# A change to a kernel

A Trainium2 kernel in raw Bass. Each change is traced through the code before it is run; then its result is given, and at the end why.

## The inputs

From the reference program:

~~~python
D_MODEL = 1024
BATCH = 1
SEQ = 256
DEPTH = 2
CHUNK = 64
N_PREV_CHUNKS = 8
BAND = CHUNK * (N_PREV_CHUNKS + 1)
MAX_REL = 128
HEAD_DIM = 64
MIX_WIDTH = D_MODEL
D_SB = MIX_WIDTH // 2
D_CA = MIX_WIDTH - D_SB
H_SB = D_SB // HEAD_DIM
H_CA = D_CA // HEAD_DIM
SB_QBLOCK = 128
D_FF = int(round(8 * D_MODEL / 3 / 256)) * 256
FFN_RESIDUAL = 0.5
ALPHA = (2 * DEPTH) ** 0.25
BETA_INIT = (8 * DEPTH) ** -0.25
LN_EPS = 1e-5
RMS_EPS = 1e-6
kernel_name = "hybrid_stickbreak_chunkattn_macaron_deepnorm"
_drawn_inputs = setup_inputs
def setup_inputs(seed: int = 0) -> dict:
    key = jax.random.key(seed)
    ks = jax.random.split(key, 32)
    f32 = jnp.float32
    L, D, F = DEPTH, D_MODEL, D_FF
    std_d = D ** -0.5
    std_f = F ** -0.5
    def nrm(k, shape, std):
        return jax.random.normal(k, shape, f32) * std
    def gain(k, shape):
        return 1.0 + 0.02 * jax.random.normal(k, shape, f32)
    x = jax.random.normal(ks[0], (BATCH, SEQ, D), f32)
    w_in = jnp.concatenate([
        nrm(ks[1], (L, D, D_SB), std_d),
        nrm(ks[2], (L, D, D_SB), std_d),
        nrm(ks[3], (L, D, D_SB), std_d * BETA_INIT),
        nrm(ks[4], (L, D, D_CA), std_d),
        nrm(ks[5], (L, D, D_CA), std_d),
        nrm(ks[6], (L, D, D_CA), std_d * BETA_INIT),
    ], axis=-1)
    return {
        "x": x,
        "ffn1_w_gate": nrm(ks[7], (L, D, F), std_d),
        "ffn1_w_up": nrm(ks[8], (L, D, F), std_d),
        "ffn1_w_down": nrm(ks[9], (L, F, D), std_f * BETA_INIT),
        "ln1_g": gain(ks[10], (L, D)),
        "ln1_b": 0.02 * jax.random.normal(ks[11], (L, D), f32),
        "w_in": w_in,
        "rel_bias": 0.1 * jax.random.normal(ks[12], (L, H_CA, 2 * MAX_REL + 1), f32),
        "sb_out_g": gain(ks[13], (L, D_SB)),
        "ca_out_g": gain(ks[14], (L, D_CA)),
        "w_out": nrm(ks[15], (L, MIX_WIDTH, D), MIX_WIDTH ** -0.5 * BETA_INIT),
        "ln2_g": gain(ks[16], (L, D)),
        "ln2_b": 0.02 * jax.random.normal(ks[17], (L, D), f32),
        "ffn2_w_gate": nrm(ks[18], (L, D, F), std_d),
        "ffn2_w_up": nrm(ks[19], (L, D, F), std_d),
        "ffn2_w_down": nrm(ks[20], (L, F, D), std_f * BETA_INIT),
        "ln3_g": gain(ks[21], (L, D)),
        "ln3_b": 0.02 * jax.random.normal(ks[22], (L, D), f32),
    }
def setup_inputs(seed=0):
    import zlib
    import numpy as np
    out = dict(_drawn_inputs(seed))
    spreads = {}
    factors = {}
    for name, (base, spread) in spreads.items():
        noise = np.random.default_rng([zlib.crc32(name.encode()), seed]).standard_normal(out[name].shape)
        drawn = base * np.exp(spread * noise) if base else spread * noise
        out[name] = __import__('jax').numpy.asarray(drawn.astype(out[name].dtype))
    for name, factor in factors.items():
        out[name] = (out[name] * factor).astype(out[name].dtype)
    return out
~~~

## The kernel

This version passes the check below. Parts that the changes do not touch are left out, as marked.

~~~python
from contextlib import ExitStack
import numpy as np
import concourse.bass as bass
from concourse import mybir
ALU = mybir.AluOpType
ACT = mybir.ActivationFunctionType
F32 = mybir.dt.float32
F32R = mybir.dt.float32r
AX_X = mybir.AxisListType.X
P = 128
D = 1024
T = 256
DEPTH = 2
F = 2816
# ... lines 15 to 18 left out
KC = D // P
FP = F // (2 * P)
UW = 2048
# ... lines 22 to 26 left out
FFN_UNITS = 3 * FP
WIN_UNITS = 12
WOUT_UNITS = 4
UNITS = 2 * FFN_UNITS + WIN_UNITS + WOUT_UNITS
SLOT_AT = (UW, 2 * UW, 0, 3 * UW)
def at(slot, c=slice(0, UW)):
    return slice(SLOT_AT[slot] + c.start, SLOT_AT[slot] + c.stop)
def seven(k, count=1):
    return slice(512 * k, 512 * (k + count))
SF = FP - 2
WINOGRAD = {1: (0, 0), 2: (6, 2), 3: (4, 1), 4: (5, 6), 5: (1, 3), 6: (2, 5), 7: (3, 4)}
ATT0 = FFN_UNITS
FFN_BASE = (0, FFN_UNITS + WIN_UNITS + WOUT_UNITS)
def unit_slots():
    order = [n % 3 for n in range(FFN_UNITS)]
    order += [a % 3 for a in range(WIN_UNITS)] + [1, 0, 2, 1]
    order += [n % 3 for n in range(FFN_UNITS)]
    seen, before = [0, 0, 0], []
# ... lines 45 to 67 left out
def trunk(nc, x_in, first_in, stream, ln_gb, mix_g, rel_band, out):
    ctx = ExitStack()
    with ctx:
        def sb(name, shape, dt=F32):
            return ctx.enter_context(nc.sbuf_tensor(name, shape, dt))
        def flat(tile):
            return tile[:, :, :].rearrange("p a b -> p (a b)")
        def sem(name):
            return ctx.enter_context(nc.semaphore(name))
        raw = sb("raw", [P, 3, UW])
        w_hi = sb("w_hi", [P, 4 * UW], F32R)
        w_lo = sb("w_lo", [P, 4 * UW], F32R)
        xT = sb("xT", [P, 2, KC, T], F32R)
        xT_hi, xT_lo = xT[:, 0, :, :], xT[:, 1, :, :]
        xn = sb("xn", [P, 2, D])
# ... lines 83 to 105 left out
        gate_sums = flat(soft_t)[:, 1024:2048].rearrange("p (c t) -> p c t", c=2)
# ... lines 107 to 117 left out
        bank = [ctx.enter_context(nc.psum_tensor(f"bank{i}", [P, 512], F32)) for i in range(8)]
# ... lines 119 to 126 left out
        raw_ready = [sem(f"raw_ready{s}") for s in range(3)]
        half_ready = sem("half_ready")
        hi_ready = sem("hi_ready")
        next_first_hi = sem("next_first_hi")
        lo_ready = sem("lo_ready")
        up_lo_first = sem("up_lo_first")
        unit_used = sem("unit_used")
        x_loaded = sem("x_loaded")
# ... lines 135 to 142 left out
        xn_done = sem("xn_done")
# ... lines 144 to 148 left out
        silu_done = sem("silu_done")
        hf_done = sem("hf_done")
# ... lines 151 to 162 left out
        parts_used = sem("parts_used")
        pure_used = sem("pure_used")
        gate_first = sem("gate_first")
        gate_copied = sem("gate_copied")
        gate_summed = sem("gate_summed")
        up_first = sem("up_first")
        up_copied = sem("up_copied")
        up_summed = sem("up_summed")
        hi_part = sem("hi_part")
        lo_part = sem("lo_part")
# ... lines 173 to 216 left out
        mlo_done = sem("mlo_done")
        stored = sem("stored")
        def used(l, rel):
            return l * UNITS + (rel + 4)
        def split(l, rel):
            return l * UNITS + (rel + 4)
        def by_head(tile, heads):
            return tile[:, :].rearrange("p (h s) -> p h s", h=len(heads))
        def it(l, f, j):
            return l * (2 * FP) + (f * FP) + j
# ... lines 227 to 233 stand in the diff
            return l * 3 + p
        def w_in_banks(a):
            return (bank[6], bank[7]) if a % 2 else (bank[0], bank[1])
        def w_in_low(a, c):
            return scratch[:, a % 2, c * T:(c + 1) * T]
        HALVES = [slice(0, UW // 2), slice(UW // 2, UW)]
        CHUNKS = ((0, 1), (1, 2), (2, 3), (3, 4), (4, 6), (6, 8))
        chunk = [flat(qT)[:, 0:768], flat(qT)[:, 768:1536], flat(kT)[:, 0:768], flat(kT)[:, 768:1536],
                 flat(v)[:, 0:1536], flat(band)[:, 0:1536]]
# ... lines 243 to 245 left out
        def x_chunk(q):
            return chunk_part(q, 0).rearrange("p (c t) -> p c t", t=T)
# ... lines 248 to 255 left out
        def _(sp):
            def load(slot, n, back=3):
                sp.wait_ge(lo_ready, n + (4 - back))
                fetch(slot, n)
            def fetch(slot, n):
                if slot == 0:
                    for c, ready in zip(HALVES, (half_ready, raw_ready[0])):
                        sp.dma_start(raw[:, 0, c], stream[n][:, c]).then_inc(ready, 16)
                else:
                    sp.dma_start(raw[:, slot, :], stream[n]).then_inc(raw_ready[slot], 16)
            def ffn_loads(l, f):
# ... lines 267 to 271 left out
                sp.wait_ge(lo_part, 2 * seven_step(l, f, 0) + 1)
# ... lines 273 to 275 left out
                sp.wait_ge(lo_part, 2 * seven_step(l, f, 1) + 1)
                sp.wait_ge(wsum_done, 3 * seven_step(l, f, 1) + 3)
                fetch(1, first + 10)
                with sp.Fori(1, SF - 1) as j:
                    load(0, first + 3 * j + 6)
                    load(2, first + 3 * j + 8)
                    sp.wait_ge(lo_part, 2 * seven_step(l, f, j + 1) + 1)
# ... lines 283 to 288 left out
            for c, ready in zip(HALVES, (g1_half_ready, raw_ready[2])):
                sp.dma_start(raw[:, 2, c], stream[2][:, c]).then_inc(ready, 16)
            sp.sem_inc(lo_ready, 5)
# ... lines 292 to 304 left out
            for tb in range(2):
                for half in range(2):
                    cols = slice(512 * half, 512 * half + 512)
                    sp.wait_ge(xn_done, 4 * (3 * DEPTH) + (2 * tb + half + 1))
                    sp.dma_start(out[tb * P:(tb + 1) * P, cols], xn[:, tb, cols]).then_inc(stored, 16)
            sp.wait_ge(stored, 64)
        @block.gpsimd
        def _(pool):
# ... lines 313 to 326 left out
            nc.gpsimd.memset(head_mean[HD:P, HD:P], 1.0 / HD).then_inc(consts, 1)
            def load_lnp(l, p):
                pool.wait_ge(xn_done, phase(l, p) * 4 + 4)
                pool.dma_start(lnp[:, :, :], ln_gb[phase(l, p)].partition_broadcast(P)).then_inc(lnp_ready, 16)
            def wait_alone(semaphore, value):
                pool.wait_ge(semaphore, value)
                pool.sem_inc(pool_steps, 1)
            def causal(tiles, b, done):
                view = sb_view(tiles, b)[:, :, 0:P]
# ... lines 336 to 346 stand in the diff
                pool.dma_start(band[:, :, :], rel_band[l]).then_inc(att_par, 16)
                wait_alone(att_par, (l + 1) * 32)
                nc.gpsimd.tensor_scalar(mixg[:, :], mixg[:, :], -0.5, None, ALU.mult).then_inc(gain_ready, 1)
                nc.gpsimd.memset(band[0:64, :, 192:256], NEG).then_inc(band_ready, 1)
                load_lnp(l, 1)
                for b in range(7):
                    if b < 6:
                        wait_alone(sp_done, l * 6 + (b + 1))
                        causal(stick_t, b, spm_done)
                    if b > 0:
# ... lines 357 to 362 stand in the diff
            act.sem_inc(unit_used, 3)
            def split_hi(l, rel, slot, filled, into=None, after=None):
                act.wait_ge(raw_ready[slot], loaded(l, slot, filled))
                if slot == 0:
                    act.wait_ge(half_ready, loaded(l, slot, filled))
                act.wait_ge(unit_used, used(l, rel - 3 if after is None else after))
                nc.scalar.activation(w_hi[:, at(slot if into is None else into)], raw[:, slot, :],
                                     ACT.Copy).then_inc(hi_ready, 1)
            def split_pure_hi():
                nc.scalar.activation(w_hi[:, at(1, seven(0, 3))], raw[:, 1, 512:2048], ACT.Copy).then_inc(hi_part, 1)
            def split_differences_hi(l, f, j):
                act.wait_ge(wsum_done, 3 * seven_step(l, f, j) + 1)
                nc.scalar.activation(w_hi[:, at(1, seven(3, 2))], wsum[:, 0:1024], ACT.Copy).then_inc(hi_part, 1)
            def split_last_parts_hi(l, f, j):
                act.wait_ge(wsum_done, 3 * seven_step(l, f, j) + 3)
                nc.scalar.activation(w_hi[:, at(1, seven(5, 2))], wsum[:, 1024:2048], ACT.Copy).then_inc(hi_ready, 1)
            def split_second_hi(l, filled, after, into):
                act.wait_ge(raw_ready[1], loaded(l, 1, filled))
                act.wait_ge(unit_used, used(l, after))
                for c, done in zip(HALVES, (first_hi, hi_ready)):
                    nc.scalar.activation(w_hi[:, at(into, c)], raw[:, 1, c], ACT.Copy).then_inc(done, 1)
# ... lines 384 to 418 left out
            def ffn(l, f):
                base = FFN_BASE[f]
                first = FILLED[base:base + 3]
                def silu(j, rel):
                    act.wait_ge(unit_used, used(l, base + rel))
                    nc.scalar.activation(sg, bank[0][:, :], ACT.Silu).then_inc(silu_done, 1)
                def silu_rows(r, tb, done):
                    act.wait_ge(*((unit_used, used(l, base + 1)) if tb else (row_done, r + 1)))
                    c = slice(tb * 256, tb * 256 + 256)
                    gate = slice(0, 256) if f else slice(256, 512)
                    nc.scalar.activation(sg[:, c], bank[4 + tb][:, gate], ACT.Silu).then_inc(done, 1)
# ... lines 430 to 432 left out
                def first_unit_hi():
                    act.wait_ge(raw_ready[1], loaded(l, 1, first[1] + 1))
                    act.wait_ge(unit_used, used(l, base + 1))
                    split_pure_hi()
                r = phase(l, 2 * f) - 1
                if r < 0:
                    for half, c in enumerate(HALVES):
                        act.wait_ge((g1_half_ready, raw_ready[2])[half], 16)
                        nc.scalar.activation(w_hi[:, at(2, c)], raw[:, 2, c],
                                             ACT.Copy).then_inc((first_hi, hi_ready)[half], 1)
                    silu(0, 0)
                    for half, c in enumerate(HALVES):
                        act.wait_ge((half_ready, raw_ready[0])[half], 16)
                        nc.scalar.activation(w_hi[:, at(0, c)], raw[:, 0, c],
                                             ACT.Copy).then_inc((first_hi, hi_ready)[half], 1)
# ... lines 448 to 451 left out
                else:
# ... lines 453 to 458 left out
                    nc.scalar.activation(h_pair, bank[6][:, :].rearrange("p (c b t) -> p c b t", c=2, b=2),
                                         ACT.Copy).then_inc(hf_done, 1)
# ... lines 461 to 469 left out
                def copy_gate(j, c):
                    act.wait_ge(*((unit_used, used(l, base + 3 * j + 2)) if c else
                                  (gate_first, wide_gate(l, f, j) + 1)))
                    nc.scalar.activation(gate_sums[:, c, :], bank[0][:, :], ACT.Copy).then_inc(gate_copied, 1)
                def silu_sums(j):
                    act.wait_ge(hf_done, it(l, f, j) + 1)
                    act.wait_ge(gate_summed, wide_gate(l, f, j) + 1)
                    nc.scalar.activation(sg.rearrange("p (c t) -> p c t", c=2), gate_sums[:, :, 0:T],
                                         ACT.Silu).then_inc(silu_done, 1)
                def copy_up(j, c):
                    act.wait_ge(*((unit_used, used(l, base + 3 * j)) if c else
                                  (up_first, (2 * l + f) * (SF - 1) + j - 1)))
                    nc.scalar.activation(ez[:, c, :], bank[0][:, :], ACT.Copy).then_inc(up_copied, 1)
                def next_gate(j):
                    split_hi(l, base + 3 * j + 5, 2, first[2] + 1 + j)
                def next_pure(j):
                    act.wait_ge(raw_ready[1], loaded(l, 1, first[1] + 1 + j))
                    act.wait_ge(pure_used, (2 * l + f) * (SF - 1) + j)
                    split_pure_hi()
                def differences(j):
                    act.wait_ge(parts_used, (2 * l + f) * (SF - 1) + j)
                    split_differences_hi(l, f, j)
                def up_hi(j):
                    split_hi(l, base + 3 * j, 0, first[0] + j)
                def last_of_h_and_parts(j):
                    act.wait_ge(unit_used, used(l, base + 3 * j + 1))
                    high_h(j)
                    split_last_parts_hi(l, f, j)
                def step(j, more=True):
                    up_hi(j + 1)
                    differences(j)
                    copy_gate(j, 0)
                    last_of_h_and_parts(j)
                    copy_gate(j, 1)
                    next_gate(j)
                    silu_sums(j)
                    copy_up(j + 1, 0)
                    if more:
                        next_pure(j + 1)
# ... lines 509 to 534 stand in the diff
                    for c, ready, done in zip(HALVES, (half_ready, raw_ready[0]), (next_first_hi, hi_ready)):
                        act.wait_ge(ready, loaded(l, 0, first[0] + FP))
                        nc.scalar.activation(w_hi[:, at(3, c)], raw[:, 0, c], ACT.Copy).then_inc(done, 1)
                act.wait_ge(hf_done, it(l, f, FP - 1) + 1)
                nc.scalar.activation(hl_hi[:, :, :].rearrange("p c (b t) -> p c b t", b=2), h_pair,
                                     ACT.Copy).then_inc(hhi_done, 1)
                if r < 3 * DEPTH - 2:
                    split_second_hi(l, first[1] + FP, base + 3 * SF + 3, 0)
                nc.scalar.preload_act_table_set("natural_log_exp_and_others")
            def evacuate(l, a):
                kind = W_IN[a][0]
                act.wait_ge(unit_used, used(l, ATT0 + a))
                for c, o in enumerate(w_in_banks(a)):
                    nc.scalar.activation(w_in_low(a, c), o[:, T:2 * T], ACT.Copy,
                                         scale=QSCALE if kind == "q" else 1.0).then_inc(w_in_copied, 1)
            def evacuate_v(l, part, tb):
                act.wait_ge(*((unit_used, used(l, ATT0 + 9 + 2 * part)) if tb else (v_block, 2 * l + part + 1)))
                if part == 1 and tb == 1:
                    nc.scalar.activation(v[:, 1, 512:768], bank[1][:, 0:256], ACT.Copy).then_inc(v_last, 1)
                    nc.scalar.activation(v[:, 1, 768:1024], bank[1][:, 256:512], ACT.Copy).then_inc(unit_evac, 1)
                else:
                    nc.scalar.activation(v[:, tb, 512 * part:512 * part + 512], bank[tb][:, :],
# ... lines 557 to 607 left out
            def mixed_hi(l, part, i):
                act.wait_ge(unit_used, used(l, ATT0 + WIN_UNITS - 1))
# ... lines 610 to 612 left out
            def attention(l):
                r = phase(l, 1) - 1
                w_in_hi(l, 2)
                for tb in range(2):
                    act.wait_ge(*((unit_used, used(l, ATT0 + 1)) if tb else (row_done, r + 1)))
# ... lines 618 to 701 left out
        def _(dve):
            def split_lo(l, rel, slot):
                dve.wait_ge(hi_ready, l * UNITS + (rel + 1))
                nc.vector.tensor_tensor(w_lo[:, at(slot)], raw[:, slot, :], w_hi[:, at(slot)].bitcast(F32),
                                        ALU.subtract).then_inc(lo_ready, 1)
            def split_up_lo(l, rel, c):
                cols = slice(c * P, (c + 1) * P)
                dve.wait_ge(hi_ready, l * UNITS + (rel + 1))
                raw_c, hi_c, lo_c = (t.rearrange("p (k d) -> p k d", k=KC)[:, :, cols]
                                     for t in (raw[:, 0, :], w_hi[:, at(0)], w_lo[:, at(0)]))
                nc.vector.tensor_tensor(lo_c, raw_c, hi_c.bitcast(F32),
                                        ALU.subtract).then_inc((up_lo_first, lo_ready)[c], 1)
# ... lines 714 to 740 left out
            def split_differences_lo(l, f, j):
                c = at(1, seven(3, 2))
                dve.wait_ge(hi_part, 2 * seven_step(l, f, j) + 2)
                nc.vector.tensor_tensor(w_lo[:, c], wsum[:, 0:1024], w_hi[:, c].bitcast(F32),
                                        ALU.subtract).then_inc(lo_part, 1)
# ... lines 746 to 770 left out
            def layer_norm(l, p):
# ... lines 772 to 780 left out
                for tb in range(2):
                    n = phase(l, p) * 2 + tb
                    k = [0]
                    def done(ins):
# ... lines 785 to 834 left out
            def gather(l, f, part):
                n = 2 * l + f
                both, three = wsum[:, 0:512], wsum[:, 512:1024]
                def add(tb, half, block, first=False, after=0):
# ... lines 839 to 841 left out
                    nc.vector.scalar_tensor_tensor(out=xn[:, tb, cols], in0=xn[:, tb, cols],
                                                   scalar=ALPHA if first else 1.0, in1=block,
                                                   op0=ALU.mult, op1=ALU.add).then_inc(m_read, 1)
                if part == 0:
                    dve.wait_ge(xn_done, phase(l, 2 * f) * 4 + 4)
# ... lines 847 to 852 left out
                elif part == 2:
                    dve.wait_ge(m_done, n * 4 + 4)
                    nc.vector.tensor_tensor(both, both, M[6][:, :], ALU.add).then_inc(m_read, 1)
                    dve.wait_ge(m_read, n * 8 + 4)
                    nc.vector.tensor_tensor(three, both, M[7][:, :], ALU.add).then_inc(m_read, 1)
# ... lines 858 to 861 left out
            def ffn(l, f):
                base = FFN_BASE[f]
                def gated(j, rel, source, first=False):
                    if not first:
                        dve.wait_ge(hlo_done, it(l, f, j))
                    dve.wait_ge(silu_done, it(l, f, j) + 1)
                    dve.wait_ge(unit_used, used(l, base + rel))
                    four = "p (c b t) -> p c b t"
                    nc.vector.scalar_tensor_tensor(out=h_pair, in0=sg.rearrange(four, c=2, b=2), scalar=0.5,
                                                   in1=source[:, :].rearrange(four, c=2, b=2), op0=ALU.mult,
                                                   op1=ALU.mult).then_inc(hf_done, 1)
                def up_sum(j, c):
                    dve.wait_ge(up_copied, 2 * wide(l, f, j) + c + 1)
                    nc.vector.tensor_tensor(ez[:, c, 0:T], ez[:, c, 0:T], ez[:, c, T:2 * T],
                                            ALU.add).then_inc(up_summed, 1)
                    if c == 0:
                        dve.wait_ge(hlo_done, it(l, f, j))
                        dve.wait_ge(silu_done, it(l, f, j) + 1)
                    dve.wait_ge(up_summed, 2 * ((2 * l + f) * (SF - 1) + j - 2) + c + 1)
# ... lines 881 to 885 left out
                    if c == 1:
                        last.then_inc(hf_done, 1)
                def h_sums(j):
                    dve.wait_ge(hf_done, it(l, f, j) + 1)
                    n = 2 * seven_step(l, f, j)
                    nc.vector.tensor_tensor(hs[:, 2, :], hs[:, 6, :], hs[:, 0, :], ALU.add).then_inc(hsum_step, 1)
                    nc.vector.tensor_tensor(hs[:, 4, :], hs[:, 0, :], hs[:, 1, :], ALU.subtract)
                    dve.wait_ge(hsum_step, n + 1)
                    nc.vector.tensor_tensor(hs[:, 3, :], hs[:, 2, :], hs[:, 1, :], ALU.subtract).then_inc(hsum_step, 1)
                    dve.wait_ge(hsum_step, n + 2)
                    nc.vector.tensor_tensor(hs[:, 5, :], hs[:, 7, :], hs[:, 3, :], ALU.subtract).then_inc(hsum_done, 1)
                def low_h(j):
                    dve.wait_ge(hhi_done, it(l, f, j) + 1)
                    nc.vector.tensor_tensor(h_lo[:, :, :], hs[:, 1:8, :], h_hi[:, :, :].bitcast(F32),
                                            ALU.subtract).then_inc(hlo_done, 1)
                def gated_rows(r, tb):
                    dve.wait_ge(*((silu_done, it(l, f, 0) + 1) if tb else (row_silu, r + 1)))
                    c = slice(tb * 256, tb * 256 + 256)
                    nc.vector.scalar_tensor_tensor(out=row_out[:, c], in0=sg[:, c], scalar=0.5,
                                                   in1=bank[4 + tb][:, slice(256, 512) if f else slice(0, 256)],
                                                   op0=ALU.mult, op1=ALU.mult).then_inc(row_h_done, 1)
                r = 2 * l + f - 1
                if r < 0:
                    for half in range(2):
                        dve.wait_ge(*((hi_ready, 3) if half else (first_hi, FIRST_HI + 1)))
                        split_half_lo(half, 2, 2)
                    gated(0, 1, bank[7], first=True)
                    h_sums(0)
                    for half in range(2):
                        dve.wait_ge(*((hi_ready, 4) if half else (first_hi, FIRST_HI + 2)))
# ... lines 916 to 918 left out
                    low_h(0)
                    split_differences_lo(l, f, 0)
                else:
                    weight_differences(l, f, 0, FILLED[base + 1] + 1)
                    split_lo(l, base + 2, 2)
                    weight_chain(l, f, 0)
                    gated_rows(r, 0)
                    gated_rows(r, 1)
                    split_lo(l, base + 3, 0)
                    h_sums(0)
                    split_pure_lo(l, f, 0)
                    split_differences_lo(l, f, 0)
                    low_h(0)
# ... lines 932 to 938 stand in the diff
                        split_lo(l, base + 3 * j + 5, 2)
                        gated(j + 1, 3 * j + 3, bank[7])
                        weight_sums(l, f, j + 1, FILLED[base + 1] + 2 + j)
                    h_sums(j + 1)
                    split_pure_lo(l, f, j + 1)
# ... lines 944 to 956 stand in the diff
                                            ALU.add).then_inc(gate_summed, 1)
                def low_parts(j):
                    split_up_lo(l, base + 3 * j + 3, 0)
                    split_differences_lo(l, f, j)
                    split_up_lo(l, base + 3 * j + 3, 1)
                    low_h(j)
                    split_last_parts_lo(l, base + 3 * j + 4)
                    gate_sum(j)
                def next_unit(j):
                    weight_sums(l, f, j + 1, FILLED[base + 1] + 2 + j)
                    split_lo(l, base + 3 * j + 5, 2)
                    up_sum(j + 1, 0)
# ... lines 969 to 974 stand in the diff
                    low_parts(j)
                    next_unit(j)
                low_parts(SF - 1)
                split_lo(l, base + 3 * SF + 2, 2)
                gather(l, f, 0)
# ... lines 980 to 992 stand in the diff
                if not last:
                    dve.wait_ge(next_first_hi, 2 * l + f + 1)
                    c = at(3, HALVES[0])
                    nc.vector.tensor_tensor(w_lo[:, c], raw[:, 0, HALVES[0]], w_hi[:, c].bitcast(F32), ALU.subtract)
                gated(FP - 1, 3 * SF + 3, M[1])
                if not last:
                    dve.wait_ge(hi_ready, l * UNITS + (base + FFN_UNITS + 1))
                    c = at(3, HALVES[1])
                    nc.vector.tensor_tensor(w_lo[:, c], raw[:, 0, HALVES[1]], w_hi[:, c].bitcast(F32),
                                            ALU.subtract).then_inc(lo_ready, 1)
                dve.wait_ge(hhi_done, it(l, f, FP - 1) + 1)
                nc.vector.tensor_tensor(hl_lo[:, :, :].rearrange("p c (b t) -> p c b t", b=2), h_pair,
                                        hl_hi[:, :, :].bitcast(F32).rearrange("p c (b t) -> p c b t", b=2),
                                        ALU.subtract).then_inc(hlo_done, 1)
# ... lines 1007 to 1010 left out
            def softplus(l, b):
                dve.wait_ge(lz_done, l * 6 + (b + 1))
                nc.vector.scalar_tensor_tensor(out=sb_view(stick_t, b), in0=by_head(Z[b], SB_BANKS[b][1]),
                                               scalar=0.0, in1=by_head(ez[:, b % 2, :], SB_BANKS[b][1]),
                                               op0=ALU.max, op1=ALU.add).then_inc(sp_done, 1)
            def softplus_lo(l, b):
                heads = SB_BANKS[b][1]
                dve.wait_ge(sp_hi_done, l * 6 + (b + 1))
                nc.vector.tensor_tensor(by_head(SP_LO[SP_AT[b]], heads), sb_view(stick_t, b),
                                        by_head(SP_HI[SP_AT[b]], heads).bitcast(F32),
                                        ALU.subtract).then_inc(sp_lo_done, 1)
            def score_sum(l, b):
# ... lines 1023 to 1026 left out
                nc.vector.tensor_tensor(s, by_head(S[b % 2], heads),
                                        band[:, every_other(heads), T - m:T], ALU.add).then_inc(sa_done, 1)
# ... lines 1029 to 1048 left out
            def square_lo(l, part, i):
                dve.wait_ge(sq_hi_done, l * 4 + (2 * part + i + 1))
                nc.vector.tensor_tensor(SP_LO[i], ez[:, i, :], SP_HI[i].bitcast(F32),
                                        ALU.subtract).then_inc(sq_lo_done, 1)
            def mix_rstd(l, part, i):
# ... lines 1054 to 1058 left out
                nc.vector.scalar_tensor_tensor(out=y2, in0=SS[i][:, :], scalar=RMS_EPS, in1=y2,
                                               op0=ALU.add, op1=ALU.mult).then_inc(newton, 1)
                dve.wait_ge(newton, 2 * g + 1)
                nc.vector.scalar_tensor_tensor(out=y, in0=y2, scalar=-3.0, in1=y,
                                               op0=ALU.add, op1=ALU.mult).then_inc(newton, 1)
# ... lines 1064 to 1072 left out
            def mixed_lo(l, part, i):
                dve.wait_ge(mhi_done, l * 4 + (2 * part + i + 1))
                c = slice(4 * part + 2 * i, 4 * part + 2 * i + 2)
                nc.vector.tensor_tensor(xT_lo[:, c, :], qT[:, c, :], xT_hi[:, c, :].bitcast(F32),
                                        ALU.subtract).then_inc(mlo_done, 1)
# ... lines 1078 to 1170 left out
        def _(pe):
# ... lines 1172 to 1175 left out
            def columns(l, rel, slot, out_bank, halves=(0, 1)):
                pe.wait_ge(lo_ready, split(l, rel))
                for c in halves:
                    for kc in range(KC):
                        w = slice(kc * 256 + c * P, kc * 256 + (c + 1) * P)
                        last = three(out_bank[:, c * T:(c + 1) * T], (w_hi[:, at(slot, w)], w_lo[:, at(slot, w)]),
                                     (xT_hi[:, kc, :], xT_lo[:, kc, :]), kc == 0, kc == KC - 1)
                if halves[-1] == 1:
                    last.then_inc(unit_used, 1)
                return last
            def value_rows(l, part, tb, half):
# ... lines 1187 to 1198 left out
                if half == 1:
                    last.then_inc(*((unit_used, 2) if tb else (v_block, 1)))
# ... lines 1201 to 1221 left out
            def turn_x(tb, count, half):
                pe.wait_ge(xn_done, count * 4 + (2 * tb + half + 1))
# ... lines 1224 to 1228 left out
            def row_products(l, rel, tb, count, turn=None):
# ... lines 1230 to 1232 left out
                def product(x, part, kc, start=False, stop=False):
                    return plain(o, x[:, kc, t], w[part][:, :, kc * 256:(kc + 1) * 256], start, stop)
                pe.wait_ge(hi_ready, l * UNITS + (rel + 2))
# ... lines 1236 to 1239 left out
                pe.wait_ge(lo_ready, split(l, rel + 1))
# ... lines 1241 to 1251 left out
                else:
                    last.then_inc(unit_used, 2)
# ... lines 1254 to 1258 left out
            def first_three(l):
# ... lines 1260 to 1274 left out
                for q, (k0, k1) in enumerate(CHUNKS):
                    pe.wait_ge(x_chunk_hi, q + 1)
                    final = q == len(CHUNKS) - 1
                    for s, into in ((0, bank[0]), (1, bank[7])):
                        pe.wait_ge(*((hi_ready, s + 1) if final else (first_hi, 2 * q + s + 1)))
                        last = all_three(s, into, range(k0, k1), 0 if s else q + 1,
                                         (first_lo, 2 * q + s + 1))
                        if final:
                            last.then_inc(unit_used, 1)
                pe.wait_ge(silu_done, it(l, 0, 0) + 1)
                for half in range(2):
                    pe.wait_ge(*((hi_ready, 3) if half else (first_hi, FIRST_HI + 1)))
                    last = all_three(2, bank[0], range(4 * half, 4 * half + 4), 0,
                                     (lo_ready, split(0, 2)) if half else (first_lo, FIRST_LO + 1))
                last.then_inc(unit_used, 1)
            def fill(count):
                for i in range(count):
                    plain(bank[3][:, 0:P], neg_one, neg_one, start=True, stop=True)
            def plain(o, w, x, start=False, stop=False):
                return nc.tensor.matmul(o, w, x, start=start, stop=stop, skip_group_check=True)
            def wide_half(o, slot, c):
                for kc in range(KC):
                    w = at(slot, slice(kc * 256 + c * P, kc * 256 + (c + 1) * P))
                    if kc % 2 == 0:
                        plain(o[:, :], w_hi[:, w], xT[:, :, kc, :], start=kc == 0)
                        last = plain(o[:, 0:T], w_lo[:, w], xT_hi[:, kc, :])
                    else:
                        plain(o[:, 0:T], w_lo[:, w], xT_hi[:, kc, :])
                        last = plain(o[:, :], w_hi[:, w], xT[:, :, kc, :], stop=kc == KC - 1)
                return last
            def last_used(n, units):
                pe.wait_ge(y_done, n * 4 + 4)
# ... lines 1307 to 1316 stand in the diff
                        pe.wait_ge(up_copied, 2 * wide(l, f, j) + 2)
# ... lines 1318 to 1329 stand in the diff
                        pe.wait_ge(up_copied, 2 * wide(l, f, j + 1) + 1)
                    wide_half(bank[0], 0, c).then_inc(unit_used if c else up_first, 1)
                def product(m, start=False, signal=None, parts=(0, 1, 2)):
                    a, b = WINOGRAD[m]
                    w = at(1, seven(b))
                    h = (h_hi[:, a, :], h_hi[:, a, :], h_lo[:, a, :])
                    d = (w_hi[:, w], w_lo[:, w], w_hi[:, w])
                    for i in parts:
                        last = plain(M[m][:, :], h[i], d[i], start=start and i == 0,
# ... lines 1339 to 1355 stand in the diff
                    up_half(j, 1)
                    product(5, signal=finished, parts=(2,))
                    product(7, signal=m_done if stop else parts_used)
                    pe.wait_ge(lo_ready, split(l, base + 3 * j + 4))
                    product(6, parts=(0,))
                def step_with_gate(j, stop=False):
                    gate_half(j, 0)
                    rest()
                    gate_half(j, 1)
# ... lines 1365 to 1371 stand in the diff
                    pe.wait_ge(row_h_done, 2 * (2 * l + f))
                    for c in range(2):
                        for tb in range(2):
                            q = 2 * c + tb
                            last = nc.tensor.transpose(bank[6][:, q * P:(q + 1) * P],
# ... lines 1377 to 1403 stand in the diff
                pe.wait_ge(lo_ready, split(l, base + FFN_UNITS - 2))
                pe.wait_ge(m_read, (2 * l + f) * 8 + 3)
                hl = [t[:, :, :].rearrange("p c (b t) -> p (c b) t", b=2) for t in (hl_hi, hl_lo)]
                for tb in range(2):
                    for half in range(2):
                        last = pair(1, (h_hi, h_lo), tb, half)
                    if tb == 1:
                        last.then_inc(unit_used, 1)
                    if tb == 0:
                        pe.wait_ge(hlo_done, it(l, f, FP))
                        pe.wait_ge(lo_ready, split(l, base + FFN_UNITS - 1))
# ... lines 1415 to 1420 left out
            def sb_scores(l, b):
# ... lines 1422 to 1427 left out
                for n, h in enumerate(heads):
                    for odd in range(2):
                        last = half_scores(Z[b + odd], odd, n, m, kT[:, h // 2, kb * P:(kb + 1) * P],
                                           qT[:, h // 2, T - m:T])
# ... lines 1432 to 1493 left out
            def w_in(l, a, halves=(0, 1)):
                if a >= 3 and halves[0] == 0:
                    pe.wait_ge(unit_evac, l * WIN_UNITS + (a - 1))
                pe.wait_ge(lo_ready, split(l, ATT0 + a))
                for c in halves:
                    last = wide_half(w_in_banks(a)[c], W_IN_AT[a], c)
                if halves[-1] == 1:
                    last.then_inc(unit_used, 1)
# ... lines 1502 to 1599 left out
def kernel(**inputs):
# ... lines 1601 to 1611 left out
    parts = [x.reshape(T, KC, P).transpose(2, 1, 0)] + [stream[i].reshape(P, KC, 256) for i in range(2)]
    first = np.concatenate([a[:, k0:k1].reshape(P, -1) for k0, k1 in ((0, 1), (1, 2), (2, 3), (3, 4), (4, 6), (6, 8))
                            for a in parts], 1)
# ... lines 1615 to 1629 left out
~~~

## The check

Each version is built for the chip and then run in the instruction-level simulator with its race detector on. The run must end, and the outputs must be finite and agree with the reference within bounds. A version can fail by a data race, a semaphore race, a deadlock, NaN or inf, wrong values, a read of memory that it has not written, or a refusal by the build. The simulator fills memory that was never written with NaN and refuses most reads of bytes that still belong to an earlier tile. The race detector takes semaphore waits and drains, with what follows from them, as order. Queue order serves between TensorE's matmuls and transposes, except in the row-tile case below; on another engine it does not order a compute instruction's write after an earlier compute instruction's read, whatever the distance. It also counts as data races, when nothing orders them, two engines on one PSUM bank and 32-partition quadrant, reads included; two matmuls from different row tiles of one tiling mode into one bank and quadrant; and two Pool instructions in which different Q7 cores both read or both write the same 16 partitions, the cores being counted from each operand's start partition. A wait on an engine's compute instruction covers its earlier compute instructions. Most reads of SBUF or PSUM bytes last written under another tensor's name are refused, padding included.

## Change 1, to the kernel above

~~~diff
--- before.py
+++ after.py
@@ -227,7 +227,7 @@
         def seven_step(l, f, j):
             return (2 * l + f) * SF + j
         def wide_gate(l, f, j):
-            return (2 * l + f) * (SF - 2) + (j - 2)
+            return (2 * l + f) * SF + (j - 1)
         def wide(l, f, j):
             return (2 * l + f) * SF + (j - 1)
         def phase(l, p):
@@ -336,11 +336,22 @@
                 nc.gpsimd.affine_select(out=view, in_=view, compare_op=ALU.is_gt, fill=0.0, base=0,
                                         pattern=[[0, len(SB_BANKS[b][1])], [1, P]],
                                         channel_multiplier=-1).then_inc(done, 1)
+            def first_step(l, f):
+                base = FFN_BASE[f]
+                wait_alone(hi_ready, l * UNITS + (base + 7))
+                wait_alone(lo_ready, split(l, base + 5))
+                raw_c, hi_c, lo_c = (t.rearrange("p (k d) -> p k d", k=KC)[:, :, P:2 * P]
+                                     for t in (raw[:, 0, :], w_hi[:, at(0)], w_lo[:, at(0)]))
+                nc.gpsimd.tensor_tensor(lo_c, raw_c, hi_c.bitcast(F32), ALU.subtract).then_inc(lo_ready, 1)
+                wait_alone(gate_copied, 2 * wide_gate(l, f, 1) + 2)
+                nc.gpsimd.tensor_tensor(gate_sums[:, :, 0:T], gate_sums[:, :, 0:T], gate_sums[:, :, T:2 * T],
+                                        ALU.add).then_inc(gate_summed, 1)
             pool.wait_ge(raw_ready[1], 64)
             pool.dma_start(xn[:, :, :], x_in.rearrange("(b p) d -> p b d", p=P)).then_inc(x_loaded, 16)
             pool.wait_ge(x_loaded, 16)
             pool.sem_inc(xn_done, 4)
             for l in range(DEPTH):
+                first_step(l, 0)
                 wait_alone(lo_ready, split(l, 15))
                 load_lnp(l, 0)
                 pool.dma_start(mixg[:, :], mix_g[l]).then_inc(att_par, 16)
@@ -357,6 +368,7 @@
                         wait_alone(w_done, l * 6 + b)
                         causal(stick_t, b - 1, wm_done)
                 load_lnp(l, 2)
+                first_step(l, 1)
         @block.scalar
         def _(act):
             nc.scalar.preload_act_table(ACT.Silu)
@@ -509,26 +521,19 @@
                     copy_up(j + 1, 1)
                 act.sem_inc(up_copied, 2)
                 next_pure(1)
-                differences(1)
-                up_hi(2)
-                last_of_h_and_parts(1)
-                act.wait_ge(hf_done, it(l, f, 1) + 1)
-                silu(2, 5)
-                next_gate(1)
-                copy_up(2, 0)
-                next_pure(2)
-                copy_up(2, 1)
-                with act.Fori(2, SF - 1) as j:
+                with act.Fori(1, SF - 1) as j:
                     step(j)
                 step(SF - 1, more=False)
                 split_hi(l, base + 3 * SF + 3, 0, first[0] + 1 + SF)
+                copy_gate(SF, 0)
                 act.wait_ge(unit_used, used(l, base + 3 * SF + 1))
                 act.wait_ge(hf_done, it(l, f, SF) + 1)
                 nc.scalar.activation(h_hi[:, 0:4, :].rearrange("p (c b) t -> p c b t", c=2), h_pair,
                                      ACT.Copy).then_inc(hhi_done, 1)
                 split_hi(l, base + 3 * SF + 4, 1, first[1] + 1 + SF)
-                silu(FP - 1, 3 * SF + 2)
+                copy_gate(SF, 1)
                 split_hi(l, base + 3 * SF + 5, 2, first[2] + 1 + SF)
+                silu_sums(SF)
                 if r < 3 * DEPTH - 2:
                     act.wait_ge(half_ready, loaded(l, 0, first[0] + FP))
                     act.wait_ge(unit_used, used(l, base + 3 * SF + 1))
@@ -932,7 +937,7 @@
                 for j in range(1):
                     split_last_parts_lo(l, base + 3 * j + 4)
                     if j == 0 and r < 0:
-                        gated(j + 1, 3 * j + 3, bank[6])
+                        gated(j + 1, 3 * j + 3, bank[7])
                         split_lo(l, base + 3 * j + 5, 2)
                         weight_sums(l, f, j + 1, FILLED[base + 1] + 2 + j)
                     elif j == 0:
@@ -944,13 +949,11 @@
                     if r < 0:
                         low_h(j + 1)
                         split_up_lo(l, base + 3 * j + 6, 0)
-                        split_up_lo(l, base + 3 * j + 6, 1)
                         split_differences_lo(l, f, j + 1)
                     else:
                         split_differences_lo(l, f, j + 1)
+                        split_up_lo(l, base + 3 * j + 6, 0)
                         low_h(j + 1)
-                        split_up_lo(l, base + 3 * j + 6, 0)
-                        split_up_lo(l, base + 3 * j + 6, 1)
                 def gate_sum(j):
                     dve.wait_ge(gate_copied, 2 * wide_gate(l, f, j) + 2)
                     nc.vector.tensor_tensor(gate_sums[:, :, 0:T], gate_sums[:, :, 0:T], gate_sums[:, :, T:2 * T],
@@ -969,6 +972,7 @@
                     split_pure_lo(l, f, j + 1)
                     up_sum(j + 1, 1)
                     h_sums(j + 1)
+                dve.wait_ge(lo_ready, split(l, base + 6))
                 split_last_parts_lo(l, base + 7)
                 next_unit(1)
                 with dve.Fori(2, SF - 1) as j:
@@ -980,13 +984,14 @@
                 up_sum(SF, 0)
                 gather(l, f, 1)
                 up_sum(SF, 1)
+                split_lo(l, base + 3 * SF + 3, 0)
                 gather(l, f, 2)
-                split_lo(l, base + 3 * SF + 3, 0)
                 dve.wait_ge(hhi_done, it(l, f, SF) + 1)
                 nc.vector.tensor_tensor(h_lo[:, 0:4, :].rearrange("p (c b) t -> p c b t", c=2), h_pair,
                                         h_hi[:, 0:4, :].bitcast(F32).rearrange("p (c b) t -> p c b t", c=2),
                                         ALU.subtract).then_inc(hlo_done, 1)
                 gather(l, f, 3)
+                gate_sum(SF)
                 split_lo(l, base + 3 * SF + 4, 1)
                 split_lo(l, base + 3 * SF + 5, 2)
                 last = 2 * l + f == 2 * DEPTH - 1
@@ -1307,10 +1312,6 @@
                 pe.sem_inc(unit_used, units)
             def ffn(l, f, count):
                 base = FFN_BASE[f]
-                def gate(j):
-                    pe.wait_ge(silu_done, it(l, f, j) + 1)
-                    pe.wait_ge(up_copied, 2 * wide(l, f, j) + 2)
-                    columns(l, base + 3 * j + 2, 2, bank[0])
                 def gate_half(j, c):
                     if c == 0:
                         pe.wait_ge(lo_ready, split(l, base + 3 * j + 2))
@@ -1318,12 +1319,9 @@
                     else:
                         pe.wait_ge(gate_copied, 2 * wide_gate(l, f, j) + 1)
                     wide_half(bank[0], 2, c).then_inc(unit_used if c else gate_first, 1)
-                def up_half(j, c, first=False):
+                def up_half(j, c):
                     if c == 0:
-                        if first:
-                            pe.wait_ge(silu_done, it(l, f, j) + 2)
-                        else:
-                            pe.wait_ge(gate_copied, 2 * wide_gate(l, f, j) + 2)
+                        pe.wait_ge(gate_copied, 2 * wide_gate(l, f, j) + 2)
                         pe.wait_ge(up_lo_first, (2 * l + f) * (SF - 1) + j)
                     else:
                         pe.wait_ge(lo_ready, split(l, base + 3 * j + 3))
@@ -1339,17 +1337,19 @@
                                      stop=signal is m_done and i == 2)
                     if signal is not None:
                         last.then_inc(signal, 1)
-                def rest(stop=False):
+                def rest(start=False, stop=False):
                     product(6, signal=m_done if stop else None, parts=(1, 2))
-                    product(4, signal=unit_used)
-                def step(j, stop=False, first=False):
+                    if start:
+                        pe.wait_ge(hf_done, it(l, f, 1) + 1)
+                    product(4, start, unit_used)
+                def step(j, stop=False):
                     n = seven_step(l, f, j)
                     finished = m_done if stop else None
                     pe.wait_ge(hlo_done, it(l, f, j) + 1)
                     pe.wait_ge(lo_part, 2 * n + 1)
                     product(2)
                     product(1, signal=finished)
-                    up_half(j, 0, first)
+                    up_half(j, 0)
                     product(3, signal=None if stop else pure_used)
                     pe.wait_ge(lo_part, 2 * n + 2)
                     product(5, parts=(0, 1))
@@ -1365,7 +1365,7 @@
                     step(j, stop)
                 if count == 0:
                     first_three(l)
-                    u1, order = 6, (2, 1, 3, 5, 7, 4, 6)
+                    pe.wait_ge(hf_done, 1)
                 else:
                     first_pair(l, base, count, 2 if f else 1)
                     columns(l, base + 2, 2, bank[0], (0,))
@@ -1377,27 +1377,29 @@
                                                        row_out[:, tb * 256 + c * P:tb * 256 + (c + 1) * P], ident)
                     last.then_inc(row_turned, 1)
                     columns(l, base + 2, 2, bank[0], (1,))
-                    u1, order = 7, (2, 1, 3, 5, 7, 6, 4)
-                columns(l, base + 3, 0, bank[u1])
+                columns(l, base + 3, 0, bank[7])
                 n = seven_step(l, f, 0)
                 pe.wait_ge(hlo_done, it(l, f, 0) + 1)
-                for i, m in enumerate(order):
-                    if i == 0:
-                        pe.wait_ge(lo_part, 2 * n + 1)
-                    elif i == 3:
-                        pe.wait_ge(lo_part, 2 * n + 2)
-                    elif i == 5:
-                        pe.wait_ge(lo_ready, split(l, base + 4))
-                    elif i == 6:
-                        pe.wait_ge(hf_done, it(l, f, 1) + 1)
-                    product(m, True, {3: pure_used, 7: parts_used, order[6]: unit_used}.get(m))
-                gate(1)
-                step(1, first=True)
+                pe.wait_ge(lo_part, 2 * n + 1)
+                product(2, True)
+                product(1, True)
+                product(3, True, pure_used)
+                pe.wait_ge(lo_part, 2 * n + 2)
+                product(5, True)
+                product(7, True, parts_used)
+                pe.wait_ge(lo_ready, split(l, base + 4))
+                product(6, True, parts=(0,))
+                pe.wait_ge(silu_done, it(l, f, 1) + 1)
+                gate_half(1, 0)
+                rest(start=True)
+                gate_half(1, 1)
+                step(1)
                 with pe.Fori(2, SF - 1) as j:
                     step_with_gate(j)
                 step_with_gate(SF - 1, stop=True)
+                gate_half(SF, 0)
                 rest(stop=True)
-                gate(SF)
+                gate_half(SF, 1)
                 pe.wait_ge(m_read, (2 * l + f) * 8 + 2)
                 columns(l, base + 3 * SF + 3, 0, M[1])
                 pe.wait_ge(hlo_done, it(l, f, FP - 1))
~~~

### Trace

1. Hunks in order.
 - `wide_gate` becomes `(2l+f)*SF + (j-1)`, indexing `gate_first`, `gate_copied` and `gate_summed`.
 - Pool gains `first_step`: the second column half of the lo split of unit `base+6` (`raw` slot 0, `w_hi`/`w_lo` `at(0)`), then the gate sum for j=1. It increments `lo_ready` and `gate_summed`, and is called before the attention work and after `load_lnp(l, 2)`.
 - ScalarE runs `step(1)` in the loop and uses `copy_gate`/`silu_sums` for SF.
 - VectorE: the first `gated(1)` reads `bank[7]`. It drops `split_up_lo(base+6, 1)`, adds a wait on `lo_ready`, moves one `split_lo`, and adds `gate_sum(SF)`.
 - TensorE: `gate` is removed, `gate_half` serves j=1 and SF, `rest(start)` is added, `bank[7]` serves both paths, and `hf_done` is awaited after `first_three`.

2. Counts of the gate semaphores. FP = 2816/256 = 11 and SF = 9. Gates now run for j=1..9, nine per ffn. `gate_copied` gains 18, and `2*wide_gate(0,0,9)+2 = 18`. For (0,1), j=1 the index is 9 and the waits are 19 and 20. `gate_first` and `gate_summed` gain 9 each. The new stride fits.

3. Does the Pool share of `gate_summed` mix with VectorE's? For l=f=0, Pool makes it 1 after `gate_copied` reaches 2. `gate_sum(2)` on VectorE waits for `gate_copied` 4, whose copies ScalarE issues after `silu_sums(1)` has waited for `gate_summed` 1. The two increments are ordered. The same wait keeps `copy_gate(2,0)` from overwriting `gate_sums` under Pool's read.

4. `lo_ready` values with l=f=0. SP gives 5, and `first_three`'s third unit makes 6 = `split(0,2)`. Then come unit 3 → 7, `split_last_parts_lo(base+4)` → 8 and `split_lo(base+5)` → 9. Pool waits for `hi_ready` 7 and `lo_ready` 9, and makes 10. VectorE waits for 10 = `split(0,6)` before `split_last_parts_lo(base+7)` makes 11. No two of VectorE's and Pool's increments of `lo_ready` run unordered, so none of them can meet a wait in another's place.

5. Are Pool's operands legal and ready? All three are SBUF. `w_hi` `at(0)` for unit 6 is complete at `hi_ready` 7. ScalarE's `up_hi(2)` waited for `raw_ready[0]`, `half_ready` and `unit_used` for base+3, so TensorE has finished with the old `w_lo` `at(0)`. Pool's columns P:2P of each 256 are disjoint from VectorE's 0:P. The write is safe.

6. TensorE at the start. `columns(base+3)` now writes `bank[7]`, where `gated(0)` reads unit 1; `pe.wait_ge(hf_done, 1)` puts that write after the read. `product(4, start, unit_used)` follows the wait `hf_done it(l,f,1)+1`, after `gated(1)` has read `bank[7]`. `gate_half(1,0)` into `bank[0]` follows `silu_done it(l,f,1)+1`. Its `up_copied` wait is 2, already given by `act.sem_inc(up_copied, 2)`.

7. Is there a cycle around step 1? TensorE issues gate half 0, product 4 (`unit_used` base+4), gate half 1 (base+5). ScalarE issues `up_hi(2)`, differences, `copy_gate(1,0)`, the last parts (needs base+4), `copy_gate(1,1)` (needs base+5), `next_gate`, `silu_sums(1)`. Pool needs only `hi_ready` 7, `lo_ready` 9 and then `gate_copied` 2. VectorE waits for Pool's first part, which does not depend on the gate. Everything advances.

8. Who may refill `raw` slot 0? In `ffn_loads` SP runs `load(0, first + 3*j + 6)`, which for j=1 is unit 9, and `load` does `sp.wait_ge(lo_ready, n + (4 - back))` = 9+1 = 10. It then DMAs over both halves of `raw[:, 0, :]`. The value 10 used to come from VectorE's second `split_up_lo`. A wait on it therefore covered VectorE's earlier `split_up_lo(l, base+6, 0)`, which reads columns 0:P of every 256 of `raw[:, 0, :]`. Now 10 comes from Pool.

9. Does Pool's increment imply that VectorE's first half has been read? Pool's waits are `hi_ready` 7 (ScalarE) and `lo_ready` 9 (VectorE's `split_lo(base+5)`). In the `r < 0` path VectorE's order is `split_last_parts_lo(4)`, `gated(1)`, `split_lo(5)`, `weight_sums(1)`, `h_sums(1)`, `split_pure_lo(1)`, `low_h(1)`, `split_up_lo(6,0)`. The value 9 is thus given before `split_up_lo(6,0)`, and covers nothing after itself. ScalarE's `up_hi(2)` waited only for loads and `unit_used` base+3, both earlier. First-half completion is signalled on `up_lo_first`, which Pool does not await.

10. Do SP's own other waits cover it? Before the loop SP waits for `lo_part` `2*seven_step(l,f,1)+1` and `wsum_done` `3*seven_step(l,f,1)+3`. These are `split_pure_lo(1)` and the sums of j=1, both ahead of `split_up_lo(6,0)` on VectorE. The first line in the loop is the slot 0 load, and the next `lo_part` wait comes after it. Lines 273 to 275 are left out, but they precede the wait for `split_pure_lo(1)`, so nothing in them is shown to reach VectorE's later read. The DMA of unit 9 into `raw` slot 0 and VectorE's read of unit 6 there have no order between them. The other ffns have the same structure, with `split_up_lo(6,0)` after `split_pure_lo(1)` and `split_differences_lo(1)`.

11. Can any engine property save it? VectorE's later wait on `lo_ready` 10 orders VectorE after Pool, not SP after VectorE. The Trainium skill's overview says that engines run in parallel and synchronize only through semaphores, so the likely earlier finish of VectorE's half is timing, not order.

12. The tail. `copy_gate(SF,0)`, the h copy, `copy_gate(SF,1)` and `silu_sums(SF)` match TensorE's `gate_half(SF,0)`, `rest(stop=True)`, `gate_half(SF,1)`. VectorE's `gate_sum(SF)` waits for 18 copies. ScalarE's `split_hi` of base+3SF+4 comes before `copy_gate(SF,1)` and does not depend on it. The moved `split_lo(base+3SF+3)` keeps the order of `lo_ready` increments. No fault appears there.

13. Weighing. Counts, banks and progress hold, and values would probably be right on a typical schedule. The missing order is in the structure of every ffn: SP's refill of `raw` slot 0 rests on a Pool increment that does not cover VectorE's half read. The forecast is that the race detector reports a data race between the slot 0 load of unit 9 and `split_up_lo(l, base+6, 0)`, first met in layer 0.

Verdict before the run: it fails with a data race (chance of passing: 6 in 100).

### Result

The version deadlocked.

~~~text
DeadlockException: Deadlock detected!
simulate(): machine quiescent with 7 timeline(s) still parked — deadlock:
  Core 0: PL waits for SP, SP waits for PL.
  The program has branches, so an instruction said to be still to come may never run.
  Core 0: PL is stuck at I-580 (DMACopy, kernel.py:350): raw_ready1 (Sem101) is 48 and must be >= 64. SP I-90 (DMACopy, kernel.py:265) adds 16 on each pass of its loop, and SP is stuck in that loop at I-7826; 12 more instructions would add to it.
  Core 0: SP is stuck at I-7826 (FusedRegOps, just before kernel.py:263): lo_ready (Sem106) is 9 and must be >= 10. PL I-587 (TensorTensor, kernel.py:345) would add 1, but comes 4 instructions after I-580, where PL is stuck; 97 more instructions would add to it.
  Core 0: DVE is stuck at I-2078 (EventSemaphore, just before kernel.py:754): lo_ready (Sem106) is 9 and must be >= 10. PL I-587 (TensorTensor, kernel.py:345) would add 1, but comes 4 instructions after I-580, where PL is stuck; 97 more instructions would add to it.
  Core 0: PE is stuck at I-4062 (EventSemaphore, just before kernel.py:1299): lo_ready (Sem106) is 9 and must be >= 10. PL I-587 (TensorTensor, kernel.py:345) would add 1, but comes 4 instructions after I-580, where PL is stuck; 97 more instructions would add to it.
  Core 0: ACT is stuck at I-821 (Activation, kernel.py:489): gate_summed (Sem147) is 0 and must be >= 1. PL I-590 (TensorTensor, kernel.py:347) would add 1, but comes 6 instructions after I-580, where PL is stuck; 15 more instructions would add to it.
~~~

## Trying a fix

PL is stuck with `raw_ready1` at 48, needing 64: that is `pool.wait_ge(raw_ready[1], 64)`, ahead of `first_step(0, 0)`. The next 16 come from inside SP's loop, whose first `load(0, ...)` needs `lo_ready` 10. Only Pool's subtraction in `first_step` raises it from 9 to 10, so Pool and SP wait for each other; DVE and PE lack the same 10, ACT lacks `gate_summed` 1. Placing `first_step(l, 0)` after the old wait set it off. The first call must precede that wait, which stays so that the x load keeps its place. Once SP moves, steps 8 to 10 of the trace apply: Pool's increment must also cover `split_up_lo(l, base+6, 0)`, so `first_step` has to await `up_lo_first` before its subtraction, for every ffn.

~~~diff
--- before.py
+++ after.py
@@ -341,4 +341,5 @@
                 wait_alone(hi_ready, l * UNITS + (base + 7))
                 wait_alone(lo_ready, split(l, base + 5))
+                wait_alone(up_lo_first, (2 * l + f) * (SF - 1) + 1)
                 raw_c, hi_c, lo_c = (t.rearrange("p (k d) -> p k d", k=KC)[:, :, P:2 * P]
                                      for t in (raw[:, 0, :], w_hi[:, at(0)], w_lo[:, at(0)]))
@@ -347,4 +348,5 @@
                 nc.gpsimd.tensor_tensor(gate_sums[:, :, 0:T], gate_sums[:, :, 0:T], gate_sums[:, :, T:2 * T],
                                         ALU.add).then_inc(gate_summed, 1)
+            first_step(0, 0)
             pool.wait_ge(raw_ready[1], 64)
             pool.dma_start(xn[:, :, :], x_in.rearrange("(b p) d -> p b d", p=P)).then_inc(x_loaded, 16)
@@ -352,5 +354,6 @@
             pool.sem_inc(xn_done, 4)
             for l in range(DEPTH):
-                first_step(l, 0)
+                if l > 0:
+                    first_step(l, 0)
                 wait_alone(lo_ready, split(l, 15))
                 load_lnp(l, 0)
~~~

Pool can now give `lo_ready` 10 before it needs SP's fourth count on `raw_ready1`. The `up_lo_first` wait puts VectorE's half read before SP's refill. VectorE reaches that half without Pool: `low_h(1)` needs only `high_h(1)`, which precedes `silu_sums(1)`, so no new cycle shows. The risk is a fault in the left-out lines, such as another user of `soft_t` or an early need for `xn`, or one in the tail that the deadlock hid. Passing is likelier than not. Chance of passing: 77 in 100.

The patched version passed the check.

The run confirms that moving the first call and adding the `up_lo_first` wait leave a version that passes; it was not run on a chip. The cycle is cured. The wait was not tested alone, so no run proves it needed. It gives up the overlap of Pool's half with VectorE's; SP could await `up_lo_first` before that load instead. The forecast's `low_h(1)` argument covers the `r < 0` path: elsewhere `split_differences_lo(1)` comes first.

## Why change 1 failed

The rule that decides comes from the code and the message: an increment behind a wait on its own queue happens only after that wait is met, and here meeting the wait needed that increment. Before the change Pool's wait was harmless, because VectorE's second `split_up_lo` let SP go on without Pool.

A chip would hang too: the waits are real semaphore waits, and the Trainium skill's page on debugging hangs names an unsatisfiable set of semaphore waits as a cause.

The trace in hindsight. Step 7 went wrong: "Pool needs only `hi_ready` 7, `lo_ready` 9 and then `gate_copied` 2." It started Pool at `first_step` and passed over the context line `pool.wait_ge(raw_ready[1], 64)`, printed in the same hunk above the call. Step 8 had even found which Pool increment SP's first load in the loop needs. Asking which SP fill makes 64, and whether it lies beyond that load, would have led to the cycle. Step 9's list of Pool's waits leaves out the same wait, and step 13's "progress hold" is false for the same reason. So is its forecast of a race in layer 0: in the first ffn SP never reaches that DMA.

The missing order in steps 8 to 10 is a separate fault that the printed lines support. No run shows it, since SP never passed its wait in the failing version, and the patched version closes it with Pool's wait for `up_lo_first`.

To carry over. When an increment moves to another engine's queue, list every wait already ahead of it there, and check that none needs, directly or through other engines, work that comes only after a wait for that increment.
